# A change to a kernel

A Trainium2 kernel in raw Bass. Each change is traced through the code before it is run; then its result is given, and at the end why.

## The inputs

From the reference program:

~~~python
D_MODEL = 1024
BATCH = 1
SEQ = 256
DEPTH = 2
MIX_W = D_MODEL
GROUP_W = MIX_W // 2
N_EVEN = (DEPTH + 1) // 2
N_ODD = DEPTH // 2
RMS_EPS = 1e-6
D_FF = 2816
HG_HEADS = 4
HG_DK = GROUP_W // HG_HEADS
HG_DV = GROUP_W // HG_HEADS
HG_CHUNK = 32
SC_CH = GROUP_W
CONV_W = 3
ML_HEADS = 4
ML_DH = GROUP_W // ML_HEADS
ML_CHUNK = 64
MB_HEADS = 4
MB_DH = GROUP_W // MB_HEADS
MB_BLOCK = 256
MB_TOPK = 3
MB_QCHUNK = 64
ROPE_THETA = 500000.0
ROPE_DIM = MB_DH // 4
AB_IN = 4 * GROUP_W + 3 * SC_CH
CD_IN = 4 * GROUP_W + 2 * ML_HEADS + 3 * GROUP_W
kernel_name = "hybrid_hgrn2_shortconv_mlstm_moba_macaron"
_drawn_inputs = setup_inputs
def setup_inputs(seed: int = 0) -> dict:
    key = jax.random.key(seed)
    ks = jax.random.split(key, 17)
    def dense(k, shape, fan_in):
        return jax.random.normal(k, shape, jnp.float32) * fan_in ** -0.5
    def gain(k, shape):
        return 1.0 + 0.02 * jax.random.normal(k, shape, jnp.float32)
    gate_bias = jnp.stack([0.1 * jax.random.normal(ks[13], (N_ODD, ML_HEADS), jnp.float32),
                           jnp.linspace(3.0, 6.0, ML_HEADS, dtype=jnp.float32)[None, :]
                           + 0.1 * jax.random.normal(ks[14], (N_ODD, ML_HEADS), jnp.float32)], axis=1)
    return {
        "x": jax.random.normal(ks[0], (BATCH, SEQ, D_MODEL), jnp.float32),
        "ffn_norm": gain(ks[1], (DEPTH, 2, D_MODEL)),
        "ffn_w_in": dense(ks[2], (DEPTH, 2, D_MODEL, 2 * D_FF), D_MODEL),
        "ffn_w_out": dense(ks[3], (DEPTH, 2, D_FF, D_MODEL), D_FF),
        "mix_norm": gain(ks[4], (DEPTH, D_MODEL)),
        "ab_w_in": dense(ks[5], (N_EVEN, D_MODEL, AB_IN), D_MODEL),
        "ab_w_out": dense(ks[6], (N_EVEN, MIX_W, D_MODEL), MIX_W),
        "hgrn_lb_logits": 0.1 * jax.random.normal(ks[7], (DEPTH + 1, HG_HEADS * HG_DK), jnp.float32),
        "hgrn_out_norm": gain(ks[8], (N_EVEN, HG_HEADS, HG_DV)),
        "conv_w": dense(ks[9], (N_EVEN, CONV_W, SC_CH), CONV_W),
        "conv_b": 0.02 * jax.random.normal(ks[10], (N_EVEN, SC_CH), jnp.float32),
        "cd_w_in": dense(ks[11], (N_ODD, D_MODEL, CD_IN), D_MODEL),
        "cd_w_out": dense(ks[12], (N_ODD, MIX_W, D_MODEL), MIX_W),
        "mlstm_gate_bias": gate_bias,
        "mlstm_out_norm": gain(ks[15], (N_ODD, ML_HEADS, ML_DH)),
        "final_norm": gain(ks[16], (D_MODEL,)),
    }
def setup_inputs(seed=0):
    import zlib
    import numpy as np
    out = dict(_drawn_inputs(seed))
    spreads = {}
    factors = {'ffn_norm': 3.174,
     'hgrn_lb_logits': 8.0,
     'hgrn_out_norm': 7.911,
     'conv_b': 4.3,
     'mlstm_out_norm': 8.0,
     'final_norm': 2.861}
    for name, (base, spread) in spreads.items():
        noise = np.random.default_rng([zlib.crc32(name.encode()), seed]).standard_normal(out[name].shape)
        drawn = base * np.exp(spread * noise) if base else spread * noise
        out[name] = jnp.asarray(drawn.astype(out[name].dtype))
    for name, factor in factors.items():
        out[name] = (out[name] * factor).astype(out[name].dtype)
    return out
~~~

## The kernel

This version passes the check below. Parts that the changes do not touch are left out, as marked.

~~~python
from contextlib import ExitStack
import numpy as np
import concourse.bass as bass
from concourse import mybir
F32 = mybir.dt.float32
F32R = mybir.dt.float32r
BF16 = mybir.dt.bfloat16
ALU = mybir.AluOpType
ACT = mybir.ActivationFunctionType
AX = mybir.AxisListType
P = 128
D = 1024
S = 256
T = S // P
KD = D // P
F = 2816
G = 512
H = G // P
PAIR = 2 * P
SLOT = KD * PAIR
ITER = F // PAIR
RING = 3
# ... lines 23 to 28 stand in the diff
SLOTS = 12 * ITER + 2 * NMIX
OUT_FFN = [0, ITER + 2, 2 * ITER + 1, 3 * ITER + 3]
OUT_MIX = [ITER - 1, 3 * ITER]
PHASES = [("ffn", 0), ("ab", 0), ("ffn", 1), ("ffn", 2), ("cd", 1), ("ffn", 3)]
CHUNKS = 28
C_FFN, C_MIX, C_HGN, C_CW, C_CB, C_MLN, C_LB, N_ROWS = 0, 32, 48, 52, 64, 68, 72, 84
CONST = dict(ident=128, ones=128, m_ij=384, m_ji=384, bd=128, reset=256, cos=256, sin=256, rot=128, sel=512)
C_AT = {}
for _n, _w in CONST.items():
    C_AT[_n] = sum(CONST[m] for m in list(CONST)[:list(CONST).index(_n)])
N_CONST = sum(CONST.values())
# ... lines 40 to 65 left out
def build(nc, x, ffn_norm, ffn_w_in, ffn_w_out, mix_norm, ab_w_in, ab_w_out, hgrn_lb_logits, hgrn_out_norm,
          conv_w, conv_b, cd_w_in, cd_w_out, mlstm_gate_bias, mlstm_out_norm, final_norm, consts, out):
    ctx = ExitStack()
    with ctx:
        def sb(name, shape, dt=F32):
            return ctx.enter_context(nc.sbuf_tensor(name, shape, dt))
        def sem(name):
            return ctx.enter_context(nc.semaphore(name))
        raw = sb("raw", [P, RING, SLOT])
        w_hi = sb("w_hi", [P, RING, SLOT], F32R)
        w_lo = sb("w_lo", [P, RING, SLOT], F32R)
        xs = sb("xs", [P, T, D])
        xn = sb("xn", [P, T, D])
# ... lines 79 to 84 left out
        cst = sb("cst", [P, N_CONST])
        prow = sb("prow", [P, P])
        pcol = sb("pcol", [P, N_ROWS])
# ... lines 88 to 92 left out
        ch = ctx.enter_context(nc.psum_tensor("ch", [P, 4, 512], F32))
# ... lines 94 to 96 left out
        ident, ones = const("ident"), const("ones")
        eps_c, one_c = col[:, 0:1], col[:, 1:2]
        half_c, ssq, lnv, rstd = col[:, 63:64], col[:, 2:6], col[:, 6:8], col[:, 56:58]
        lb, oml = col[:, 8:12], col[:, 12:16]
        lbt, lbe = col[:, 16:20], col[:, 20:32]
        gcol = col[:, 32:40]
        nmax, rsum = col[:, 40:48], col[:, 48:56]
        def gain(at):
            return pcol[:, at:at + 1]
# ... lines 106 to 109 left out
        b_q = m4(7)
        b_kt = mix[:, 0, :].rearrange("p (h t d) -> p h t d", h=H, t=T)
        b_at = mix[:, 1, :].rearrange("p (h t d) -> p h t d", h=H, t=T)
        b_v = mix[:, 8, :].rearrange("p (t c) -> p t c", t=T)
        b_s = mix[:, 9:13, :].rearrange("p n c -> p (n c)")[:, 0:7 * G].rearrange("p (c h v) -> p c h v", c=7, h=H)
        b_g = m4(13)
        b_c, b_z = m4(14), mix[:, 2:4, :].rearrange("p n c -> p (n c)")[:, 0:H * (S + 2)].rearrange("p (h s) -> p h s", h=H)
        b_o, b_sq = xn[:, 0, :].rearrange("p (h s) -> p h s", h=H), xn[:, 1, :].rearrange("p (h s) -> p h s", h=H)
        b_u, b_bg, b_rs = m4(5), m4(4), m4(7)
# ... lines 119 to 127 left out
        c_rn = m4(11)
        row = mix[0:H, 11:13, :].rearrange("p n c -> p (n c)").rearrange("p (n s) -> p n s", s=S)
        slot_in = [sem(f"slot_in{r}") for r in range(RING)]
# ... lines 131 to 136 stand in the diff
        lb_sub, lb_exp = sem("lb_sub"), sem("lb_exp")
        dve, actq = sem("dve_order"), sem("act_order")
        x_ready = sem("x_ready")
        ssq_ready = sem("ssq_ready")
        rstd_ready = sem("rstd_ready")
        pool_order = sem("pool_order")
        xn_ready = sem("xn_ready")
        tp_ready = sem("tp_ready")
        xt_ready, xh_ready, xl_ready = sem("xt_ready"), sem("xh_ready"), sem("xl_ready")
        gate_ready, up_ready, gate_silu = sem("gate_ready"), sem("up_ready"), sem("gate_silu")
        hid, hid_hi, hid_lo = sem("hid"), sem("hid_hi"), sem("hid_lo")
        acc_done = sem("acc_done")
        chunk, chunk_out = sem("chunk"), sem("chunk_out")
        y_f, y_h, y_l = sem("y_f"), sem("y_h"), sem("y_l")
        f_ready, lf_ready, b_ready, e_ready, kd_ready, q_ready = (sem(n) for n in ("f_ready", "lf_ready", "b_ready", "e_ready", "kd_ready", "q_ready"))
        hg_at, hg_ev, hg_ds, hg_s, hg_o, hg_oc, hg_ss, hg_rs = (sem(n) for n in ("hg_at", "hg_ev", "hg_ds", "hg_s", "hg_o", "hg_oc", "hg_ss", "hg_rs"))
        gt_mm, gt_na, gt_ln, gt_rows, gt_tp, gt_col, gt_bc, gt_pre, gt_dt = (sem(n) for n in ("gt_mm", "gt_na", "gt_ln", "gt_rows", "gt_tp", "gt_col", "gt_bc", "gt_pre", "gt_dt"))
        mb_rot, mb_cos, mb_qk, mb_s, mb_sm, mb_p, mb_pn, mb_pt, mb_ptc, mb_o = (sem(n) for n in ("mb_rot", "mb_cos", "mb_qk", "mb_s", "mb_sm", "mb_p", "mb_pn", "mb_pt", "mb_ptc", "mb_o"))
        ml_s, ml_w, ml_n, ml_h, ml_sq, ml_ss, ml_ar, ml_rs = (sem(n) for n in ("ml_s", "ml_w", "ml_n", "ml_h", "ml_sq", "ml_ss", "ml_ar", "ml_rs"))
        y_out, out_done = sem("y_out"), sem("out_done")
        def slot3(t, r):
# ... lines 158 to 170 stand in the diff
                sp.dma_start(dst, src).then_inc(slot_in[pos], 16)
            def ffn(f, at):
                win, wout = ffn_w_in[f // 2, f % 2], ffn_w_out[f // 2, f % 2]
                def step(i, first=False):
                    n = FFN_BASE[f] + 3 * i
                    for kind in range(2):
                        load(kind, n + kind, slot3(raw, kind),
                             win[:, bass.ds(kind * F + i * PAIR, PAIR)].rearrange("(k p) n -> p k n", p=P), first)
                    load(2, n + 2, slot2(raw, 2),
# ... lines 180 to 185 stand in the diff
                win, wout = (ab_w_in, cd_w_in)[m][0], (ab_w_out, cd_w_out)[m][0]
                for s in range(14):
                    g, half = (AB_COLS, CD_COLS)[m][s]
                    c0 = g * G + half * PAIR + (2 * H if m == 1 and g >= 4 else 0)
                    n = MIX_BASE[m] + s
                    load(n % RING, n, slot3(raw, n % RING), win[:, c0:c0 + PAIR].rearrange("(k p) n -> p k n", p=P))
# ... lines 192 to 200 left out
            for t in range(T):
                sp.wait_ge(y_out, t + 1)
                sp.dma_start(out[0, t * P:(t + 1) * P, :], xn[:, t, :]).then_inc(out_done, 16)
            sp.wait_ge(out_done, 16 * T)
        @block.gpsimd
        def _(pool):
            pool.memset(zb[:, :], 0.0).then_inc(setup, 1)
            pool.memset(eps_c, EPS).then_inc(setup, 1)
            pool.memset(one_c, 1.0).then_inc(setup, 1)
            pool.memset(half_c, -0.5).then_inc(setup, 1)
            pool.memset(wgate[:, :, :], 0.0).then_inc(setup, 1)
            pool.dma_start(fgain[:, :], final_norm.rearrange("(a n) -> a n", a=1).broadcast_to([P, D])).then_inc(fg_in, 16)
# ... lines 213 to 216 left out
                                   cd_w_in[0][:, 4 * G + H * j:4 * G + H * j + H].rearrange("(k p) n -> p k n", p=P)).then_inc(fg_in, 16)
                pool.dma_start(gbias[:, :], mlstm_gate_bias[0].rearrange("j h -> h j")).then_inc(fg_in, 16)
            for m in range(7):
# ... lines 220 to 233 stand in the diff
                        pool.tensor_tensor(buf[:, :, :], buf[:, :, :], cos, ALU.mult).then_inc(mb_cos, 1)
# ... lines 235 to 242 stand in the diff
                                (C_CW, conv_w[0].rearrange("w (h p) -> (w h) p", p=P)),
                                (C_CB, conv_b[0].rearrange("(h p) -> h p", p=P)),
                                (C_MLN, mlstm_out_norm[0]),
                                (C_LB, hgrn_lb_logits.rearrange("r (h p) -> (r h) p", p=P))):
                    ae.dma_start(prow[at:at + src.shape[0], :], src).then_inc(small_in, 16)
            order = [0]
            def own(ins):
                order[0] += 1
                ins.then_inc(actq, 1)
                ae.wait_ge(actq, order[0])
            def round_slot(pos, landed):
                ae.wait_ge(slot_in[pos], landed)
                ae.activation(w_hi[:, pos, :], raw[:, pos, :], ACT.Copy).then_inc(hi_done, 1)
# ... lines 256 to 259 left out
            def split_in(f, i, kind):
                n = FFN_BASE[f] + RING + kind
                ae.wait_ge((gate_ready, up_ready)[kind], 2 * ITER * f + 2 * i + 2)
                round_slot(n % RING, 16 * (n // RING + 1) + 16 * i)
            def norm(m):
                for t in range(T):
                    for half in range(2):
                        ae.wait_ge(x_ready, 4 * m + 2 * t + half + 1)
                        c = slice(512 * half, 512 * half + 512)
                        ins = ae.activation(xn[:, t, c], xs[:, t, c], ACT.Square, accum_out=ssq[:, 2 * t + half:2 * t + half + 1])
# ... lines 270 to 275 stand in the diff
                    ae.wait_ge(xt_ready, 4 * m + b + 1)
                    ae.activation(x_hi[sl], act[sl], ACT.Copy).then_inc(xh_ready, 1)
            def ffn(f):
                def step(i, last=False, f_first=False):
                    q0 = 2 * ITER * f + 2 * i
                    def hidden(j):
                        ae.wait_ge(hid, q0 + j + 1)
                        ae.activation(y_hi[:, j, :], act[:, j, :], ACT.Copy).then_inc(hid_hi, 1)
                    if not f_first:
                        split_out(f, i)
                    for j in range(2):
                        ae.wait_ge(gate_ready, q0 + j + 1)
                        ae.activation(f_sig[:, j, :], ch[:, 2 * j, 0:S], ACT.Silu).then_inc(gate_silu, 1)
                        if j == 0:
                            hidden(0)
                    if not last:
                        split_in(f, i, 0)
                    hidden(1)
                    if not last:
                        split_in(f, i, 1)
# ... lines 296 to 301 left out
            def after(m, s):
                if s < 0:
                    ae.wait_ge(out_used, OUT_MIX[m])
                elif s < 14:
                    ae.wait_ge(chunk, CHUNKS * m + 2 * s + 2)
                else:
                    ae.wait_ge(out_used, OUT_MIX[m] + s - 13)
                n = MIX_BASE[m] + s + RING
                round_slot(n % RING, 16 * (n // RING + 1))
            def chunks(m, s, *moves):
                for j in range(2):
                    c = 2 * s + j
                    ae.wait_ge(chunk, CHUNKS * m + c + 1)
                    src = ch[:, c % 4, 0:S]
                    for k, (dst, func, scale) in enumerate(moves):
                        ins = ae.activation(dst(j), src, func, scale=scale)
                    ins.then_inc(chunk_out, 1)
                after(m, s)
            def y_split(parts):
                for k0, k1, count in parts:
                    ae.wait_ge(y_f, count)
                    ae.activation(y_hi[:, k0:k1, :], act[:, k0:k1, :], ACT.Copy).then_inc(y_h, 1)
            def mixer_ab():
# ... lines 325 to 359 stand in the diff
                for s in (14, 15, 16):
                    after(0, s)
            def mixer_cd():
                after(1, -1)
# ... lines 364 to 371 left out
                for h in range(H):
# ... lines 373 to 375 left out
                    ae.activation(c_dt[:, h, S:384], c_dt[:, h, S:384], ACT.Exp, bias=gcol[:, H + h:H + h + 1]).then_inc(gt_dt, 1)
# ... lines 377 to 386 left out
                for h in range(H):
                    ae.wait_ge(ml_ar, h + 1)
                    own(ae.activation(c_rn[:, h, :], c_rn[:, h, :], ACT.Ln))
                    ae.activation(c_rn[:, h, :], c_rn[:, h, :], ACT.Exp, scale=-0.5).then_inc(ml_rs, 1)
# ... lines 391 to 402 left out
                for h in range(H):
                    ae.wait_ge(mb_pt, h + 1)
                    ae.activation(c_pt[:, h, :], ch[:, h, 0:384], ACT.Copy).then_inc(mb_ptc, 1)
                after(1, 14)
                for p in range(2):
                    for h in (2 * p, 2 * p + 1):
                        ae.wait_ge(mb_o, h + 1)
                        ae.activation(act[:, 4 + h, :], ch[:, h, 0:S], ACT.Copy).then_inc(y_f, 1)
                    y_split([(4 + 2 * p, 6 + 2 * p, 7 + 2 * p)])
# ... lines 412 to 427 stand in the diff
                elif kind == "ab":
                    mixer_ab()
# ... lines 430 to 433 left out
        def _(v):
            order = [0]
            def own(ins):
                order[0] += 1
                ins.then_inc(dve, 1)
                v.wait_ge(dve, order[0])
            def rest(n, pos, wait_used=True):
                v.wait_ge(hi_done, n + 1)
                v.tensor_tensor(w_lo[:, pos, :], raw[:, pos, :], w_hi[:, pos, :].bitcast(F32), ALU.subtract).then_inc(lo_done, 1)
            def residual(m, scale, t):
                if m:
                    v.wait_ge(acc_done, 2 * (m - 1) + t + 1)
                    for half in range(2):
                        dst = xs[:, t, 512 * half:512 * half + 512]
                        v.scalar_tensor_tensor(out=dst, in0=acc[:, 2 * t + half, :], scalar=scale, in1=dst, op0=ALU.mult, op1=ALU.add).then_inc(x_ready, 1)
            def norm(m, gains, scale):
# ... lines 450 to 456 stand in the diff
                    g = pcol[:, gains + 4 * half:gains + 4 * half + 4].unsqueeze(2).broadcast_to([P, 4, P])
                    v.tensor_tensor(act[:, 4 * half:4 * half + 4, t * P:(t + 1) * P],
                                    ch[:, b, :].rearrange("p (k s) -> p k s", k=4), g, ALU.mult).then_inc(xt_ready, 1)
                def low(b):
# ... lines 461 to 463 left out
                    v.tensor_tensor(x_lo[sl], act[sl], x_hi[sl].bitcast(F32), ALU.subtract).then_inc(xl_ready, 1)
                residual(m, scale, 0)
                residual(m, scale, 1)
                scaled(0)
                scaled(1)
                gained(0)
                gained(1)
                low(0)
                low(1)
                gained(2)
# ... lines 474 to 481 stand in the diff
                        v.wait_ge(gate_silu, q0 + j + 1)
                        v.wait_ge(up_ready, q0 + j + 1)
                        v.tensor_tensor(act[:, j, :], ch[:, 2 * j + 1, 0:S], f_sig[:, j, :], ALU.mult).then_inc(hid, 1)
                        v.wait_ge(hid_hi, q0 + j + 1)
                        v.tensor_tensor(y_lo[:, j, :], act[:, j, :], y_hi[:, j, :].bitcast(F32), ALU.subtract).then_inc(hid_lo, 1)
# ... lines 487 to 505 stand in the diff
            def sigmoid(buf):
                own(v.tensor_scalar(buf, buf, 1.0, None, ALU.add))
                own(v.reciprocal(buf, buf))
            def y_rest(parts):
                for k0, k1, count in parts:
                    v.wait_ge(y_h, count)
                    v.tensor_tensor(y_lo[:, k0:k1, :], act[:, k0:k1, :], y_hi[:, k0:k1, :].bitcast(F32), ALU.subtract).then_inc(y_l, 1)
            def mixer_ab():
                def forget(p):
                    h = slice(2 * p, 2 * p + 2)
                    v.wait_ge(chunk_out, 2 * p + 2)
                    own(v.tensor_scalar(b_f[:, h, :], b_f[:, h, :], 0.5, 0.5, ALU.mult, ALU.add))
                    for a in (2 * p, 2 * p + 1):
                        v.tensor_scalar(b_f[:, a, :], b_f[:, a, :], oml[:, a:a + 1], lb[:, a:a + 1], ALU.mult, ALU.add).then_inc(dve, 1)
                    order[0] += 2
                    v.wait_ge(dve, order[0])
                    v.tensor_scalar(b_kc[:, h, :], b_f[:, h, :], -1.0, 1.0, ALU.mult, ALU.add).then_inc(f_ready, 1)
                def cumulate(p):
# ... lines 524 to 530 left out
                    for a in (2 * p, 2 * p + 1):
                        bb = b_b[:, a, :].rearrange("p (c s) -> p c s", s=HGC)
                        ins = v.tensor_tensor(b_lf[:, a, :].rearrange("p (c s) -> p c s", s=HGC),
                                              bb[:, :, HGC - 1:HGC].broadcast_to([P, S // HGC, HGC]), bb, ALU.subtract)
                    ins.then_inc(b_ready, 1)
                def keys(p):
                    h = slice(2 * p, 2 * p + 2)
                    v.wait_ge(e_ready, p + 1)
                    own(v.tensor_tensor(b_kd[:, h, :], b_kc[:, h, :], b_b[:, h, :], ALU.mult))
# ... lines 540 to 546 stand in the diff
                    for c in range(4 * t, min(4 * t + 4, 7)):
                        for h in range(H):
                            src = acc[:, c % 4, h * P:(h + 1) * P]
                            if c == 0:
                                ins = v.tensor_copy(b_s[:, 0, h, :], src)
                            else:
                                ins = v.scalar_tensor_tensor(out=b_s[:, c, h, :], in0=b_s[:, c - 1, h, :],
                                                             scalar=b_eb[:, h, c * HGC + HGC - 1:c * HGC + HGC], in1=src, op0=ALU.mult, op1=ALU.add)
                            ins.then_inc(dve, 1)
# ... lines 556 to 589 stand in the diff
                            ins = v.tensor_scalar(b_c[:, h, :], b_z[:, h, 2:S + 2], gain(C_CW + 2 * H + h), gain(C_CB + h), ALU.mult, ALU.add)
                        else:
                            ins = v.scalar_tensor_tensor(out=b_c[:, h, :], in0=b_z[:, h, w:S + w], scalar=gain(C_CW + w * H + h), in1=b_c[:, h, :], op0=ALU.mult, op1=ALU.add)
# ... lines 593 to 610 stand in the diff
                v.wait_ge(gt_mm, 1)
                v.wait_ge(fg_in, 64)
                v.tensor_scalar(row[:, 0, :], acc[0:H, 0, 0:S], gbias[:, 0:1], None, ALU.add)
                own(v.tensor_scalar(row[:, 1, :], acc[32:32 + H, 0, 0:S], gbias[:, 1:2], None, ALU.add))
                v.scalar_tensor_tensor(out=row[:, 2, :], in0=row[:, 1, :], scalar=-1.0, in1=row[:, 1, :], op0=ALU.mult, op1=ALU.min).then_inc(gt_na, 1)
# ... lines 616 to 624 left out
                v.tensor_tensor(row[:, 7, :], row[:, 6, :], row[:, 4, :], ALU.subtract).then_inc(gt_rows, 1)
                v.tensor_scalar(c_oe[:, :, :], c_oe[:, :, :], 0.5, 0.5, ALU.mult, ALU.add).then_inc(dve, 1)
# ... lines 627 to 631 left out
                for h in range(H):
                    v.wait_ge(gt_bc, h + 1)
                    v.tensor_tensor(c_dt[:, h, 0:S], acc[:, h, 0:S], const("m_ji")[:, 0:S], ALU.add)
                    v.tensor_tensor(c_dt[:, h, S:384], acc[:, h, P:S], const("m_ji")[:, S:384], ALU.add).then_inc(gt_pre, 1)
                for s in (4, 5, 6):
                    after(1, s)
                for h in range(H):
                    v.wait_ge(ml_s, h + 1)
                    v.wait_ge(gt_dt, h + 1)
                    v.tensor_tensor(c_dt[:, h, :], acc[:, h, 0:384], c_dt[:, h, :], ALU.mult).then_inc(ml_w, 1)
# ... lines 642 to 654 left out
                for h in range(H):
                    v.wait_ge(ml_rs, h + 1)
                    own(v.scalar_tensor_tensor(out=c_h[:, h, :], in0=c_h[:, h, :], scalar=gain(C_MLN + h), in1=c_rn[:, h, :], op0=ALU.mult, op1=ALU.mult))
                    ins = v.tensor_tensor(act[:, h, :], c_h[:, h, :], c_oe[:, h, :], ALU.mult)
                    if h % 2:
                        ins.then_inc(y_f, 1)
                sin = const("sin").unsqueeze(1).broadcast_to([P, 2, S])
                def rotary(n, buf):
                    for half in range(2):
                        v.wait_ge(mb_rot, 2 * n + half + 1)
                        ins = v.tensor_tensor(c_rs[:, n, 512 * half:512 * half + 512].rearrange("p (h s) -> p h s", h=2),
# ... lines 666 to 670 left out
                    v.tensor_tensor(buf[:, :, :], buf[:, :, :], c_rs[:, n, :].rearrange("p (h s) -> p h s", h=H), ALU.add).then_inc(mb_qk, 1)
# ... lines 672 to 678 left out
                for h in range(H):
# ... lines 680 to 683 left out
                    v.tensor_scalar(nmax[:, 2 * h:2 * h + 2], nmax[:, 2 * h:2 * h + 2], -(P ** -0.5), None, ALU.mult).then_inc(mb_sm, 1)
                for h in range(H):
                    v.wait_ge(mb_p, h + 1)
                    own(v.reciprocal(rsum[:, 2 * h:2 * h + 2], rsum[:, 2 * h:2 * h + 2]))
                    v.tensor_scalar(c_p[:, h, 0:P], c_p[:, h, 0:P], rsum[:, 2 * h:2 * h + 1], None, ALU.mult)
                    v.tensor_scalar(c_p[:, h, P:384], c_p[:, h, P:384], rsum[:, 2 * h + 1:2 * h + 2], None, ALU.mult).then_inc(mb_pn, 1)
# ... lines 690 to 715 stand in the diff
            for kind, f in PHASES:
                norm(m, gains[m], scale)
                m += 1
                if kind == "ffn":
                    ffn(f)
# ... lines 721 to 724 left out
                scale = 0.5 if kind == "ffn" else 1.0
            for t in range(T):
                residual(6, scale, t)
            v.wait_ge(fg_in, 64)
# ... lines 729 to 735 stand in the diff
            def three(dst, l_hi, l_lo, r_hi, r_lo, start, stop):
                pe.matmul(dst, l_hi, r_hi, start=start, stop=False, skip_group_check=True)
                pe.matmul(dst, l_hi, r_lo, start=False, stop=False, skip_group_check=True)
                return pe.matmul(dst, l_lo, r_hi, start=False, stop=stop, skip_group_check=True)
            def channels(dst, pos, j, first=None):
                c = slice(j * P, (j + 1) * P)
                for t in ((None,) if first is None else range(T)):
                    i = slice(0, S) if t is None else slice(t * P, (t + 1) * P)
                    if t is not None:
                        pe.wait_ge(xl_ready, 4 * first + 2 * t + 2)
# ... lines 746 to 764 left out
            def norm(m):
                for t in range(T):
                    pe.wait_ge(xn_ready, 2 * m + t + 1)
# ... lines 768 to 771 left out
            def ffn(f, m):
                def step(i, last=False, first=None):
                    q0 = 2 * ITER * f + 2 * i
                    n0 = FFN_BASE[f] + 3 * i
                    for j in range(2):
                        if j == 0:
                            pe.wait_ge(lo_done, n0 + 1)
                        channels(ch[:, 2 * j, 0:S], 0, j, first if j == 0 else None).then_inc(gate_ready, 1)
                        if j == 0:
                            pe.wait_ge(lo_done, n0 + 2)
                        channels(ch[:, 2 * j + 1, 0:S], 1, j).then_inc(up_ready, 1)
                    pe.wait_ge(lo_done, n0 + 3)
                    for j in range(2):
                        pe.wait_ge(hid_lo, q0 + j + 1)
                        ins = project(2, [(j, j)], False, last and j == 1)
                    if not last:
                        ins.then_inc(out_used, 1)
# ... lines 789 to 794 left out
            def slot(m, s, first=None):
                n = MIX_BASE[m] + s
                pe.wait_ge(lo_done, n + 1)
                for j in range(2):
                    c = 2 * s + j
                    if c >= 4:
                        pe.wait_ge(chunk_out, CHUNKS * m + c - 3)
                    dst = ch[:, c % 4, 0:S]
                    if s in TOK[m]:
                        ins = tokens(dst, n % RING, j)
                    else:
                        ins = channels(dst, n % RING, j, first if c == 0 else None)
                    ins.then_inc(chunk, 1)
            def out_slot(m, s, y_count):
                n = MIX_BASE[m] + 14 + s
                pe.wait_ge(lo_done, n + 1)
                pe.wait_ge(y_l, y_count)
                k0 = (AB_ROWS, CD_ROWS)[m][s]
                ins = project(n % RING, [(0, k0), (1, k0 + 1)], s == 0, s == 3)
# ... lines 814 to 820 stand in the diff
                for h in range(H):
                    for t in range(T):
                        pe.transpose(acc[:, h, t * P:(t + 1) * P], b_kc[:, h, t * P:(t + 1) * P], ident)
                    for t in range(T):
# ... lines 825 to 843 stand in the diff
                        pe.matmul(acc[:, h, t * P:(t + 1) * P], b_v[:, t, h * P:(h + 1) * P], b_at[:, h, t, :], start=True, stop=False, skip_group_check=True)
                        for c in range(max(4 * t, 1), 4 * t + 4):
# ... lines 846 to 857 stand in the diff
            def mixer_cd():
                slot(1, 0, 4)
# ... lines 860 to 877 left out
                pe.wait_ge(chunk_out, CHUNKS + 12)
# ... lines 879 to 883 left out
                pe.wait_ge(chunk_out, CHUNKS + 16)
# ... lines 885 to 896 left out
                def rotate(n, buf, moved):
                    for half in range(2):
                        pe.wait_ge(chunk_out, CHUNKS + moved + 2 * half)
# ... lines 900 to 912 left out
                pe.wait_ge(chunk_out, 2 * CHUNKS)
# ... lines 914 to 919 left out
                for h in range(H):
                    pe.wait_ge(mb_ptc, h + 1)
                    g = slice(h * P, (h + 1) * P)
                    pe.matmul(ch[:, h, 0:S], c_v[:, 0, g], c_pt[:, h, 0:S], start=True, stop=False, skip_group_check=True)
# ... lines 924 to 933 stand in the diff
                norm(m)
                if kind == "ffn":
                    if m:
                        pe.wait_ge(x_ready, 4 * m + 4)
                m += 1
# ... lines 939 to 944 stand in the diff
_INS = ["x", "ffn_norm", "ffn_w_in", "ffn_w_out", "mix_norm", "ab_w_in", "ab_w_out", "hgrn_lb_logits", "hgrn_out_norm",
        "conv_w", "conv_b", "cd_w_in", "cd_w_out", "mlstm_gate_bias", "mlstm_out_norm", "final_norm"]
# ... lines 947 to 957 left out
~~~

## The check

Each version is built for the chip and then run in the instruction-level simulator with its race detector on. The run must end, and the outputs must be finite and agree with the reference within bounds. A version can fail by a data race, a semaphore race, a deadlock, NaN or inf, wrong values, a read of memory that it has not written, or a refusal by the build. The simulator fills memory that was never written with NaN and refuses most reads of bytes that still belong to an earlier tile.

## Change 1, to the kernel above

~~~diff
--- before.py
+++ after.py
@@ -23,6 +23,7 @@
 NMIX = 18
 HGC = 32
 EPS = 1e-6
+ROOT_D = 32.0
 MASKED = -1e30
 FFN_BASE = [0, 3 * ITER + NMIX, 6 * ITER + NMIX, 9 * ITER + 2 * NMIX]
 MIX_BASE = [3 * ITER, 9 * ITER + NMIX]
@@ -131,6 +132,7 @@
         hi_done = sem("hi_done")
         lo_done = sem("lo_done")
         out_used = sem("out_used")
+        ident_in = sem("ident_in")
         small_in, x_in, const_in, fg_in = sem("small_in"), sem("x_in"), sem("const_in"), sem("fg_in")
         setup = sem("setup")
         prow_t, pcol_done = sem("prow_t"), sem("pcol_done")
@@ -158,13 +160,15 @@
             return t[:, r, :].rearrange("p (k n) -> p k n", k=KD)
         def slot2(t, r):
             return t[:, r, :].rearrange("p (r n) -> p r n", r=2)
-        AB_COLS = [(1, 0), (1, 1), (0, 0), (0, 1), (3, 0), (3, 1), (2, 0), (2, 1), (5, 0), (5, 1), (6, 0), (6, 1), (4, 0), (4, 1)]
+        AB_COLS = [(1, 0), (1, 1), (2, 0), (2, 1), (0, 0), (0, 1), (3, 0), (3, 1), (5, 0), (5, 1), (6, 0), (6, 1), (4, 0), (4, 1)]
         CD_COLS = [(3, 0), (3, 1), (0, 0), (0, 1), (1, 0), (1, 1), (2, 0), (2, 1), (4, 0), (4, 1), (5, 0), (5, 1), (6, 0), (6, 1)]
         AB_ROWS, CD_ROWS = [0, 2, 4, 6], [0, 2, 4, 6]
-        TOK = (6, 7), (6, 7, 12, 13)
+        TOK = (2, 3), (6, 7, 12, 13)
         block = ctx.enter_context(nc.Block())
         @block.sync
         def _(sp):
+            for t in range(T):
+                sp.dma_start(xs[:, t, :], x[0, t * P:(t + 1) * P, :]).then_inc(x_in, 16)
             def load(pos, n, dst, src, first=False):
                 if not first:
                     sp.wait_ge(lo_done, n - (RING - 1))
@@ -180,6 +184,7 @@
                          wout[bass.ds(i * PAIR, PAIR), :].rearrange("(r p) n -> p r n", p=P), first)
                 if f == 0:
                     step(0, True)
+                    sp.dma_start(cst[:, P:N_CONST], consts[:, P:N_CONST]).then_inc(const_in, 16)
                 with sp.Fori(1 if f == 0 else 0, ITER) as i:
                     step(i)
             def mixer(m):
@@ -220,14 +225,11 @@
                 for t in range(T):
                     n = 2 * m + t
                     pool.wait_ge(ssq_ready, n + 1)
-                    pool.tensor_tensor(lnv[:, t:t + 1], ssq[:, 2 * t:2 * t + 1], ssq[:, 2 * t + 1:2 * t + 2], ALU.add).then_inc(pool_order, 1)
-                    pool.wait_ge(pool_order, 3 * n + 1)
-                    pool.tensor_scalar(lnv[:, t:t + 1], lnv[:, t:t + 1], 1.0 / D, EPS, ALU.mult, ALU.add).then_inc(pool_order, 1)
-                    pool.wait_ge(pool_order, 3 * n + 2)
-                    pool.tensor_tensor(rstd[:, t:t + 1], lnv[:, t:t + 1], half_c, ALU.pow).then_inc(pool_order, 1)
-                    pool.wait_ge(pool_order, 3 * n + 3)
-                    pool.sem_inc(rstd_ready, 1)
+                    pool.tensor_scalar(lnv[:, t:t + 1], ssq[:, 2 * t:2 * t + 1], ssq[:, 2 * t + 1:2 * t + 2], EPS * D, ALU.add, ALU.add).then_inc(pool_order, 1)
+                    pool.wait_ge(pool_order, n + 1)
+                    pool.tensor_tensor(rstd[:, t:t + 1], lnv[:, t:t + 1], half_c, ALU.pow).then_inc(rstd_ready, 1)
                 if m == 4:
+                    pool.wait_ge(const_in, 16)
                     cos = const("cos").unsqueeze(1).broadcast_to([P, H, S])
                     for n, buf in enumerate((c_q, c_k)):
                         pool.wait_ge(mb_rot, 2 * n + 2)
@@ -235,8 +237,7 @@
         @block.scalar
         def _(ae):
             def loads():
-                ae.dma_start(xs[:, :, :], x[0].rearrange("(t p) d -> p t d", p=P)).then_inc(x_in, 16)
-                ae.dma_start(cst[:, :], consts).then_inc(const_in, 16)
+                ae.dma_start(cst[:, 0:P], consts[:, 0:P]).then_inc(ident_in, 16)
                 for at, src in ((C_FFN, ffn_norm.rearrange("l j (k p) -> (l j k) p", p=P)),
                                 (C_MIX, mix_norm.rearrange("l (k p) -> (l k) p", p=P)),
                                 (C_HGN, hgrn_out_norm[0]),
@@ -270,6 +271,8 @@
                     ins.then_inc(ssq_ready, 1)
                 if m == 6:
                     return
+                if m == 0:
+                    round_slot(0, 16)
                 for b in range(4):
                     t, half = b // 2, b % 2
                     sl = (slice(None), slice(4 * half, 4 * half + 4), slice(t * P, (t + 1) * P))
@@ -325,35 +328,39 @@
                 after(0, -1)
                 for s in (0, 1):
                     chunks(0, s, (lambda j: b_f[:, 2 * s + j, :], ACT.Tanh, 0.5))
-                for s in (2, 3):
-                    chunks(0, s, (lambda j: b_q[:, 2 * s - 4 + j, :], ACT.Silu, 1.0))
-                for s in (4, 5):
-                    chunks(0, s, (lambda j: b_g[:, 2 * s - 8 + j, :], ACT.Silu, 1.0))
                 ae.preload_act_table_set("natural_log_exp_and_others")
+                ae.wait_ge(lb_sub, 1)
+                ae.activation(lbe, lbe, ACT.Exp).then_inc(lb_exp, 1)
                 for p in range(2):
                     ae.wait_ge(f_ready, p + 1)
                     ae.activation(b_lf[:, 2 * p:2 * p + 2, :], b_f[:, 2 * p:2 * p + 2, :], ACT.Ln).then_inc(lf_ready, 1)
+                chunks(0, 2, (lambda j: b_v[:, j, 0:PAIR], ACT.Copy, 1.0))
                 for p in range(2):
                     h = slice(2 * p, 2 * p + 2)
                     ae.wait_ge(b_ready, p + 1)
                     ae.activation(b_lf[:, h, :], b_lf[:, h, :], ACT.Exp)
                     own(ae.activation(b_eb[:, h, :], b_b[:, h, :], ACT.Exp))
                     ae.activation(b_b[:, h, :], b_b[:, h, :], ACT.Exp, scale=-1.0).then_inc(e_ready, 1)
+                chunks(0, 3, (lambda j: b_v[:, j, PAIR:2 * PAIR], ACT.Copy, 1.0))
+                ae.preload_act_table_set("silu_and_others")
+                for s in (4, 5):
+                    chunks(0, s, (lambda j: b_q[:, 2 * s - 8 + j, :], ACT.Silu, 1.0))
                 for s in (6, 7):
-                    chunks(0, s, (lambda j: b_v[:, j, (s - 6) * PAIR:(s - 5) * PAIR], ACT.Copy, 1.0))
+                    chunks(0, s, (lambda j: b_g[:, 2 * s - 12 + j, :], ACT.Silu, 1.0))
+                ae.preload_act_table_set("natural_log_exp_and_others")
                 for s in (8, 9):
                     chunks(0, s, (lambda j: b_c[:, 2 * s - 16 + j, :], ACT.Copy, 1.0))
-                chunks(0, 10, (lambda j: b_u[:, j, :], ACT.Copy, 1.0))
                 for h in range(H):
                     ae.wait_ge(hg_o, h + 1)
                     ae.activation(b_o[:, h, :], acc[:, h, 0:S], ACT.Copy)
                     ae.activation(b_sq[:, h, :], acc[:, h, 0:S], ACT.Square).then_inc(hg_oc, 1)
-                chunks(0, 11, (lambda j: b_u[:, 2 + j, :], ACT.Copy, 1.0))
+                chunks(0, 10, (lambda j: b_u[:, j, :], ACT.Copy, 1.0))
                 for h in range(H):
                     ae.wait_ge(hg_ss, h + 1)
                     own(ae.activation(b_rs[:, h, :], acc[:, h, 0:S], ACT.Ln, bias=eps_c, scale=1.0 / P))
                     ae.activation(b_rs[:, h, :], b_rs[:, h, :], ACT.Exp, scale=-0.5).then_inc(hg_rs, 1)
                 ae.preload_act_table_set("silu_and_others")
+                chunks(0, 11, (lambda j: b_u[:, 2 + j, :], ACT.Copy, 1.0))
                 for s in (12, 13):
                     chunks(0, s, (lambda j: b_bg[:, 2 * s - 24 + j, :], ACT.Copy, 1.0))
                     y_split(([(0, 4, 1), (4, 6, 2)], [(6, 8, 3)])[s - 12])
@@ -412,16 +419,14 @@
                 for s in (15, 16):
                     after(1, s)
             loads()
-            ae.preload_act_table_set("natural_log_exp_and_others")
+            ae.preload_act_table_set("silu_and_others")
             ae.wait_ge(setup, 4)
-            for n in range(RING):
-                round_slot(n, 16)
-            ae.wait_ge(lb_sub, 1)
-            ae.activation(lbe, lbe, ACT.Exp).then_inc(lb_exp, 1)
-            ae.preload_act_table_set("silu_and_others")
             m = 0
             for kind, f in PHASES:
                 norm(m)
+                if m == 0:
+                    for n in range(1, RING):
+                        round_slot(n, 16)
                 m += 1
                 if kind == "ffn":
                     ffn(f)
@@ -450,7 +455,7 @@
                 def scaled(t):
                     v.wait_ge(rstd_ready, 2 * m + t + 1)
                     v.wait_ge(x_ready, 4 * m + 2 * t + 2)
-                    v.tensor_scalar(xn[:, t, :], xs[:, t, :], rstd[:, t:t + 1], None, ALU.mult).then_inc(xn_ready, 1)
+                    v.tensor_scalar(xn[:, t, :], xs[:, t, :], rstd[:, t:t + 1], ROOT_D, ALU.mult, ALU.mult).then_inc(xn_ready, 1)
                 def gained(b):
                     t, half = b // 2, b % 2
                     v.wait_ge(tp_ready, 4 * m + b + 1)
@@ -474,8 +479,12 @@
                 gained(3)
                 low(2)
                 low(3)
+                n = 1 if m == 0 else (0, *MIX_BASE, *FFN_BASE)[(0, 1, 4, 5, 2, 6)[m]] + 1
+                rest(n, n % RING)
+                if m == 0:
+                    rest(2, 2)
             def ffn(f):
-                def step(i, last=False, f_first=False):
+                def step(i, last=False, late=False, f_first=False):
                     q0 = 2 * ITER * f + 2 * i
                     n0 = FFN_BASE[f] + 3 * i
                     def hidden(j):
@@ -487,19 +496,16 @@
                     if not f_first:
                         rest(n0 + 2, 2)
                     hidden(0)
+                    hidden(1)
                     if not last:
                         rest(n0 + 3, 0)
-                    hidden(1)
-                    if not last:
-                        rest(n0 + 4, 1)
-                first = 0
+                        if not late:
+                            rest(n0 + 4, 1)
                 if f == 0:
                     step(0, f_first=True)
-                    first = 1
-                with v.Fori(first, ITER - 1 if f == 3 else ITER) as i:
+                with v.Fori(1 if f == 0 else 0, ITER - 1) as i:
                     step(i)
-                if f == 3:
-                    step(ITER - 1, last=True)
+                step(ITER - 1, last=(f == 3), late=True)
             def after(m, s):
                 n = MIX_BASE[m] + s + RING
                 rest(n, n % RING)
@@ -540,7 +546,7 @@
                     v.tensor_tensor(b_kc[:, h, :], b_kc[:, h, :], b_lf[:, h, :], ALU.mult).then_inc(kd_ready, 1)
                 def queries(p):
                     h = slice(2 * p, 2 * p + 2)
-                    v.wait_ge(chunk_out, 8)
+                    v.wait_ge(chunk_out, 10 + 2 * p)
                     v.tensor_tensor(b_q[:, h, :], b_q[:, h, :], b_eb[:, h, :], ALU.mult).then_inc(q_ready, 1)
                 def states(t):
                     v.wait_ge(hg_ds, t + 1)
@@ -556,34 +562,48 @@
                         order[0] += H
                         v.wait_ge(dve, order[0])
                     v.sem_inc(hg_s, 1)
+                def heads():
+                    for h in range(H):
+                        v.wait_ge(hg_rs, h + 1)
+                        own(v.scalar_tensor_tensor(out=b_o[:, h, :], in0=b_o[:, h, :], scalar=gain(C_HGN + h), in1=b_rs[:, h, :], op0=ALU.mult, op1=ALU.mult))
+                        ins = v.tensor_tensor(act[:, h, :], b_o[:, h, :], b_g[:, h, :], ALU.mult)
+                    ins.then_inc(y_f, 1)
+                lower_bound()
+                v.wait_ge(const_in, 16)
                 after(0, -1)
                 forget(0)
                 after(0, 0)
                 forget(1)
-                for s in range(1, 6):
-                    after(0, s)
+                after(0, 1)
                 for p in range(2):
                     cumulate(p)
-                after(0, 6)
+                after(0, 2)
                 for p in range(2):
                     keys(p)
-                    queries(p)
-                after(0, 7)
+                after(0, 3)
+                after(0, 4)
+                queries(0)
+                after(0, 5)
+                queries(1)
+                after(0, 6)
                 for h in range(H):
                     v.wait_ge(hg_at, h + 1)
                     v.tensor_copy(b_kt[:, h, :, :], acc[:, h, 0:S].rearrange("p (t d) -> p t d", t=T))
                     v.tensor_tensor(b_at[:, h, :, :], acc[:, h, S:2 * S].rearrange("p (t d) -> p t d", t=T),
                                     const("bd").unsqueeze(1).broadcast_to([P, T, P]), ALU.mult).then_inc(hg_ev, 1)
+                after(0, 7)
+                states(0)
                 after(0, 8)
-                states(0)
+                states(1)
                 after(0, 9)
-                states(1)
                 own(v.memset(b_z[:, :, 0:2], 0.0))
                 for p in range(2):
                     after(0, 10 + p)
                     h = slice(2 * p, 2 * p + 2)
                     v.wait_ge(chunk_out, 22 + 2 * p)
                     own(v.tensor_tensor(b_z[:, h, 2:S + 2], b_c[:, h, :], b_u[:, h, :], ALU.mult))
+                    if p == 0:
+                        heads()
                 for w in (2, 1, 0):
                     for h in range(H):
                         if w == 2:
@@ -593,18 +613,13 @@
                         ins.then_inc(dve, 1)
                     order[0] += H
                     v.wait_ge(dve, order[0])
-                for h in range(H):
-                    v.wait_ge(hg_rs, h + 1)
-                    own(v.scalar_tensor_tensor(out=b_o[:, h, :], in0=b_o[:, h, :], scalar=gain(C_HGN + h), in1=b_rs[:, h, :], op0=ALU.mult, op1=ALU.mult))
-                    ins = v.tensor_tensor(act[:, h, :], b_o[:, h, :], b_g[:, h, :], ALU.mult)
-                ins.then_inc(y_f, 1)
                 for p in range(2):
                     h = slice(2 * p, 2 * p + 2)
                     v.wait_ge(chunk_out, 26 + 2 * p)
                     v.tensor_tensor(act[:, 4 + 2 * p:6 + 2 * p, :], b_c[:, h, :], b_bg[:, h, :], ALU.mult).then_inc(y_f, 1)
                     y_rest(([(0, 4, 1), (4, 6, 2)], [(6, 8, 3)])[p])
                     after(0, 12 + p)
-                for s in (14, 15, 16):
+                for s in (14, 15):
                     after(0, s)
             def mixer_cd():
                 after(1, -1)
@@ -690,26 +705,24 @@
                 after(1, 13)
                 after(1, 14)
                 y_rest([(4, 6, 6), (6, 8, 7)])
-                for s in (15, 16):
-                    after(1, s)
-            for n in range(RING):
-                rest(n, n)
+                after(1, 15)
+            v.wait_ge(x_in, 16 * T)
+            v.sem_inc(x_ready, 4)
             v.wait_ge(prow_t, 1)
-            v.tensor_copy(pcol[:, :], ch[:, 0, 0:N_ROWS]).then_inc(pcol_done, 1)
+            v.tensor_copy(pcol[:, :], ch[:, 2, 0:N_ROWS]).then_inc(pcol_done, 1)
             v.wait_ge(pcol_done, 1)
-            rows = pcol[:, C_LB:C_LB + 12].rearrange("p (r h) -> p r h", r=3)
-            own(v.tensor_tensor(lbt, rows[:, 0, :], rows[:, 1, :], ALU.max))
-            own(v.tensor_tensor(lbt, lbt, rows[:, 2, :], ALU.max))
-            e = lbe.rearrange("p (r h) -> p r h", r=3)
-            v.tensor_tensor(e, rows, lbt.unsqueeze(1).broadcast_to([P, 3, H]), ALU.subtract).then_inc(lb_sub, 1)
-            v.wait_ge(lb_exp, 1)
-            own(v.tensor_tensor(lbt, e[:, 0, :], e[:, 1, :], ALU.add))
-            own(v.tensor_tensor(lbt, lbt, e[:, 2, :], ALU.add))
-            own(v.reciprocal(lbt, lbt))
-            own(v.tensor_tensor(lb, e[:, 0, :], lbt, ALU.mult))
-            own(v.tensor_scalar(oml, lb, -1.0, 1.0, ALU.mult, ALU.add))
-            v.wait_ge(x_in, 16)
-            v.sem_inc(x_ready, 4)
+            def lower_bound():
+                rows = pcol[:, C_LB:C_LB + 12].rearrange("p (r h) -> p r h", r=3)
+                own(v.tensor_tensor(lbt, rows[:, 0, :], rows[:, 1, :], ALU.max))
+                own(v.tensor_tensor(lbt, lbt, rows[:, 2, :], ALU.max))
+                e = lbe.rearrange("p (r h) -> p r h", r=3)
+                v.tensor_tensor(e, rows, lbt.unsqueeze(1).broadcast_to([P, 3, H]), ALU.subtract).then_inc(lb_sub, 1)
+                v.wait_ge(lb_exp, 1)
+                own(v.tensor_tensor(lbt, e[:, 0, :], e[:, 1, :], ALU.add))
+                own(v.tensor_tensor(lbt, lbt, e[:, 2, :], ALU.add))
+                own(v.reciprocal(lbt, lbt))
+                own(v.tensor_tensor(lb, e[:, 0, :], lbt, ALU.mult))
+                own(v.tensor_scalar(oml, lb, -1.0, 1.0, ALU.mult, ALU.add))
             scale = 1.0
             gains = [0, C_MIX, 8, 16, C_MIX + 8, 24]
             m = 0
@@ -729,7 +742,7 @@
             for t in range(T):
                 v.wait_ge(rstd_ready, 2 * 6 + t + 1)
                 v.wait_ge(x_ready, 4 * 6 + 2 * t + 2)
-                own(v.tensor_scalar(xn[:, t, :], xs[:, t, :], rstd[:, t:t + 1], None, ALU.mult))
+                own(v.tensor_scalar(xn[:, t, :], xs[:, t, :], rstd[:, t:t + 1], ROOT_D, ALU.mult, ALU.mult))
                 v.tensor_tensor(xn[:, t, :], xn[:, t, :], fgain[:, :], ALU.mult).then_inc(y_out, 1)
         @block.tensor
         def _(pe):
@@ -814,7 +827,7 @@
                 if s < 3:
                     ins.then_inc(out_used, 1)
             def mixer_ab():
-                for s in range(8):
+                for s in range(7):
                     slot(0, s, 1)
                 pe.wait_ge(kd_ready, 2)
                 pe.wait_ge(q_ready, 2)
@@ -825,19 +838,19 @@
                         c = slice(t * P, (t + 1) * P)
                         ins = pe.matmul(acc[:, h, S + t * P:S + (t + 1) * P], b_kd[:, h, c], b_q[:, h, c], start=True, stop=True)
                     ins.then_inc(hg_at, 1)
-                slot(0, 8)
+                slot(0, 7)
                 pe.wait_ge(hg_ev, H)
-                pe.wait_ge(chunk_out, 16)
+                pe.wait_ge(chunk_out, 8)
                 for t in range(T):
                     if t:
-                        slot(0, 9)
+                        slot(0, 8)
                         pe.wait_ge(hg_s, 1)
                     for c in range(4 if t == 0 else 3):
                         r = slice(HGC * c, HGC * (c + 1))
                         for h in range(H):
                             ins = pe.matmul(acc[:, c, h * P:(h + 1) * P], b_kt[r, h, t, :], b_v[r, t, h * P:(h + 1) * P], start=True, stop=True)
                     ins.then_inc(hg_ds, 1)
-                slot(0, 10)
+                slot(0, 9)
                 pe.wait_ge(hg_s, 2)
                 for h in range(H):
                     for t in range(T):
@@ -846,12 +859,12 @@
                             s = slice(c * HGC, (c + 1) * HGC)
                             ins = pe.matmul(acc[:, h, s], b_s[:, c - 1, h, :], b_q[:, h, s], start=False, stop=(c == 4 * t + 3), skip_group_check=True)
                     ins.then_inc(hg_o, 1)
-                slot(0, 11)
+                slot(0, 10)
                 for h in range(H):
                     pe.wait_ge(hg_oc, h + 1)
                     pe.matmul(acc[:, h, 0:S], ones, b_sq[:, h, :], start=True, stop=True).then_inc(hg_ss, 1)
-                slot(0, 12)
-                slot(0, 13)
+                for s in (11, 12, 13):
+                    slot(0, s)
                 pe.wait_ge(hg_rs, H)
                 for s, count in enumerate((1, 1, 2, 3)):
                     out_slot(0, s, count)
@@ -924,10 +937,10 @@
                     pe.matmul(ch[:, h, P:S], c_v[:, 1, g], c_pt[:, h, S:384], start=False, stop=True, skip_group_check=True).then_inc(mb_o, 1)
                 for s, count in ((1, 5), (2, 6), (3, 7)):
                     out_slot(1, s, count)
-            pe.wait_ge(const_in, 16)
+            pe.wait_ge(ident_in, 16)
             pe.wait_ge(small_in, 7 * 16)
             pe.wait_ge(setup, 5)
-            pe.transpose(ch[:, 0, 0:N_ROWS], prow[0:N_ROWS, :], ident[0:N_ROWS, 0:N_ROWS]).then_inc(prow_t, 1)
+            pe.transpose(ch[:, 2, 0:N_ROWS], prow[0:N_ROWS, :], ident[0:N_ROWS, 0:N_ROWS]).then_inc(prow_t, 1)
             pe.wait_ge(pcol_done, 1)
             m = 0
             for kind, f in PHASES:
@@ -939,6 +952,7 @@
                 if kind == "ffn":
                     ffn(f, m)
                 elif kind == "ab":
+                    pe.wait_ge(const_in, 16)
                     mixer_ab()
                 else:
                     mixer_cd()
~~~

### Trace

1. The diff, in order.
- `ROOT_D = 32.0` is added.
- Semaphore `ident_in` is added.
- `AB_COLS` and `TOK` are reordered: v at slots 2,3, q at 4,5, g at 6,7.
- SP now loads `xs` in two DMAs on `x_in`.
- SP loads `cst[:, P:]` on `const_in` after `step(0, True)`.
- Pool norm has two instructions instead of three, and waits `const_in` at m == 4.
- Scalar `loads` keeps `cst[:, 0:P]` on `ident_in`.
- Scalar `norm` at m == 0 does `round_slot(0, 16)`; slots 1,2 are rounded after that norm.
- Scalar `mixer_ab` is reordered, and the lower-bound Exp moves there.
- Vector `scaled` multiplies by `ROOT_D`.
- Vector `norm` ends with `rest(n, ...)`, plus `rest(2, 2)` at m == 0.
- Vector `ffn` step gets `late`.
- Vector `mixer_ab` is reordered, with `heads()` and `lower_bound()`; `after(0, 16)` and `after(1, 16)` go.
- The vector prologue drops `for n in range(RING): rest(n, n)`; `pcol` is copied from `ch[:, 2]`.
- PE: slots move in `mixer_ab`, `ident_in` replaces `const_in` in the prologue, and `const_in` is waited before `mixer_ab`.

2. Is the new norm arithmetic equal? `lnv = ssq0 + ssq1 + EPS * D`, `rstd = lnv ** -0.5`, then `xs * rstd * 32`. Since 32 = sqrt(1024), this equals (mean + EPS)^-0.5. Both users, `scaled` and the final loop, carry `ROOT_D`. `pool_order` rises once per n, so `wait_ge(pool_order, n + 1)` matches n = 0..13. `rstd_ready` now rises on the producing instruction. The operands are SBUF only, which GPSIMD may use. Closed.

3. Does `x_in` at 32 mean that all of x has landed? Two DMAs share the semaphore, 16 each, and the only wait is `v.wait_ge(x_in, 16 * T)`, the full sum. The Trainium skill's DMA page says that the full increment means landed data, and the hazard it names concerns intermediate values. Closed.

4. Who waits for the constants? The PE identity is columns 0:128, guarded by `ident_in`. `ones` is column 128 on, first read in `mixer_ab`, behind `pe.wait_ge(const_in, 16)`. Vector uses of `bd` and `m_ji` come after `v.wait_ge(const_in, 16)`; pool's `cos` has its own wait. Closed.

5. `ch[:, 2, 0:N_ROWS]` is written by the transpose and read by the copy behind `prow_t`. PE continues only after `pcol_done`. Closed.

6. Which rest covers which slot in the first phase? `rest(n, pos)` is the only printed writer of `w_lo[:, pos, :]` and raises `lo_done` by one. The removed loop did n = 0, 1, 2. The replacement is `n = 1 if m == 0 else (...)[...] + 1`, then `rest(n, n % RING)`, then at m == 0 `rest(2, 2)`. By precedence m == 0 gives n = 1, so n = 1 and 2 are covered. Where is n = 0? The suspicion is followed through every vector line before the first ffn step.

7. The vector program from the prologue: `wait_ge(x_in, 32)`, `sem_inc(x_ready, 4)`, `prow_t`, the copy, `pcol_done`, the `lower_bound` definition, then the PHASES loop into `norm(0, ...)`. In norm, the lines are `residual` (nothing at m == 0 since `if m:` is false), `scaled`, `gained`, `low`, then the two rests. The only unprinted lines there, 461 to 463, are inside `low`, an unchanged body run four times per norm. The old program already made rest 0 in the removed loop, so an unchanged line making it too would have doubled it. `ffn(0)` calls `step(0, f_first=True)`: no `rest(n0 + 2, 2)`, then `hidden(0)`, `hidden(1)`, `rest(3, 0)`, `rest(4, 1)`. So `rest(0, 0)` is never issued, although the scalar engine does `round_slot(0, 16)` for it.

8. Consequence at the PE, f = 0, i = 0, n0 = 0. `pe.wait_ge(lo_done, 1)` is met by `rest(1, 1)`, which waits hi_done 2. Then `channels(ch[:, 0, 0:S], 0, 0, 0)` runs on slot 0. `three` multiplies by the high and low parts of both operands, and the low part of slot 0 is `w_lo[:, 0, :]`. Nothing has written those bytes; the first writer is `rest(3, 0)`, queued after `hidden(1)`, which waits `up_ready` 2 and so follows this PE read. The body of `channels` is partly left out, but the slot's `lo_done` gate and `three` both rest on the low part. The read is of never-written SBUF, and the simulator holds NaN there.

9. Does any earlier fault precede that? SP `load(0, 3, ...)` waits `lo_done` 1. That comes from `rest(1, 1)`, which waited for hi_done 2, so the rounding that read raw slot 0 is complete. No race there. The norm chain before it closed in steps 2 to 5.

10. The counts afterwards. Every `lo_done` value is one low. Step 0: `wait_ge(lo_done, 3)` is met by `rest(3, 0)`, since rests 1, 2, 3 make three. `hidden(0)` needs `up_ready` 1 and `hidden(1)` needs 2; both need only `lo_done` 2, so no cycle. Middle trip i = 5, n0 = 15: `wait_ge(lo_done, 16)` needs rest 16, the previous step's `rest(n0 + 4, 1)`; 17 needs rest 17, at the head of this step; 18 needs rest 18, after `hidden(1)`. Last trip i = 10, n0 = 30: 33 is met by `rest(33, 0)`. So the phase runs through.

11. In `mixer_ab`, norm at m = 1 issues `rest(34, 1)` and the count is 34. PE slot 0 waits 34 and passes; slot 1 (n = 34) waits 35. Vector is in `lower_bound()` at `wait_ge(lb_exp, 1)`, before `after(0, -1)`. Scalar issues the Exp only after `chunks(0, 1)`, which needs `chunk` 3 from PE slot 1. That is a cycle: PE on vector, vector on scalar, scalar on PE. With rest 0 present the count would be 35 and slot 1 would run, so this hang is a second effect of the same omission. It lies after the whole first ffn.

12. Do the other bases match? Index (0,1,4,5,2,6)[m] gives MIX_BASE[0]=33, FFN_BASE[1]=51, FFN_BASE[2]=84, MIX_BASE[1]=117, FFN_BASE[3]=135, each plus 1. These are exactly the rests that `late` and the dropped s = 16 leave out (33 + 16 + 3 = 52). Closed.

13. The mixer reorder. Slots 2,3 carry `b_v`, so `chunk_out` 8 is right at PE. q slots 4,5 end at 10 and 12, matching `10 + 2 * p`. `b_rs` shares m4(7) with `b_q`; its Ln waits `hg_ss`, which PE raises after the last `b_q` matmul. `heads` reads `b_g` after `chunk_out` 22, above the 16 needed. Closed.

14. Weighing: the missing `rest(0, 0)` is certain on every schedule. It is met first as the PE's read of unwritten `w_lo` slot 0 in the very first gate matmul. The hang in `mixer_ab` would come much later. The forecast is a failure by a read of never-written memory, with NaN or the hang as the other labels it could wear.

Verdict before the run: it reads memory that it has not written, or goes out of bounds (chance of passing: 3 in 100).

### Result

The version read memory that it had not written, or went out of bounds.

~~~text
RuntimeError: Attempt to read data for sbuf tensor w_lo (id: 8) accessed memory that's uninitialized
~~~

## Trying a fix

Steps 6 to 8 found it: the message's `w_lo` is the tensor whose slot 0 the first gate matmul reads, because the change removed `rest(0, 0)` with the prologue loop. A repair must issue that rest before `rest(1, 1)`, so `lo_done` again counts slots in order.

~~~diff
--- before.py
+++ after.py
@@ -480,4 +480,6 @@
                 low(2)
                 low(3)
+                if m == 0:
+                    rest(0, 0)
                 n = 1 if m == 0 else (0, *MIX_BASE, *FFN_BASE)[(0, 1, 4, 5, 2, 6)[m]] + 1
                 rest(n, n % RING)
~~~

`rest(0, 0)` waits `hi_done` 1, which the scalar `round_slot(0, 16)` raises inside `norm(0)`, so no cycle forms. `lo_done` 1 then means slot 0, and the count is 35 when `mixer_ab` starts, so PE slot 1 runs and the Exp follows. The other bases already continue without gap or double. The remaining risk is a race among the reordered mixer buffers whose definitions are left out, which the first fault could hide. Chance of passing: 88 in 100.

The patched version passed the check.

The run confirms that `rest(0, 0)` was the missing piece and that no second fault shows in the simulator; the patched version was not run on a chip. The patch cures the fault. It gives up only an overlap: slot 0's remainder is queued behind `low(3)`, where by the code it could stand after `scaled(1)`. False in the cause: "the first gate matmul reads". The first matmul of `three` takes `l_hi, r_hi`.

## Why change 1 failed

The deciding rule comes from the code: a counting semaphore says how many increments have arrived, not which slot is ready. Before the change, the prologue loop issued the three rests in slot order, so each count stood for its own load. On a chip, by the code, the first gate products would use whatever bytes the slot held, and the short count would later hang the first mixer.

The trace in hindsight. The forecast was right, and by the real cause. Steps 6 to 8 decided it: no `rest(0, 0)`, a wait of 1 met by `rest(1, 1)`, first writer `rest(3, 0)`.

False in step 14: "in the very first gate matmul". The low part of slot 0 enters at the second or third matmul of that group, and the unprinted call in `channels` decides which.

Step 11's hang recounts: 34 rests against a wait for 35, with `lb_exp` behind `chunk` 3. The patched version lacks it, since its count reaches 35. Step 8 rested partly on left-out lines of `channels`; the message settles that `w_lo` is read. The patched version bears out the closures of steps 2 to 5, 12 and 13 in the simulator only.

To carry over. When a prologue loop that prepares ring slots is broken up and moved, list every index it covered and find each one's new call, because a counting semaphore such as `lo_done` lets slot 1's increment satisfy the wait meant for slot 0. Then recount the later waits, since one missing increment can also close a cycle further on.
